# A change to a kernel

A Trainium2 kernel in raw Bass. Each change is traced through the code before it is run; then its result is given, and at the end why.

## The inputs

From the reference program:

~~~python
D_MODEL = 1024
BATCH = 1
SEQ = 2048
DEPTH = 1
GRID_W = 64
Q_BLOCK = 128
ROPE_THETA = 10000.0
EPS = 1e-6
D_MIX = D_MODEL
A_HEAD_DIM = 64
A_WIDTH = D_MIX // 2
A_HEADS = A_WIDTH // A_HEAD_DIM
A_KV_HEADS = 2
B_WIDTH = D_MIX - A_WIDTH
B_V_HEAD_DIM = 128
B_HEADS = B_WIDTH // B_V_HEAD_DIM
B_NOPE_DIM = 64
B_ROPE_DIM = 32
B_QK_DIM = B_NOPE_DIM + B_ROPE_DIM
B_Q_RANK = 384
B_KV_RANK = 256
_SIZES = (
    A_WIDTH,
    A_KV_HEADS * A_HEAD_DIM,
    A_KV_HEADS * A_HEAD_DIM,
    A_WIDTH,
    B_Q_RANK,
    B_KV_RANK,
    B_ROPE_DIM,
    B_WIDTH,
)
N_IN = int(sum(_SIZES))
_SPLITS = tuple(int(v) for v in np.cumsum(_SIZES)[:-1])
kernel_name = "hybrid_gqa_mla_parallel_groups"
_drawn_inputs = setup_inputs
def setup_inputs(seed: int = 0) -> dict:
    key = jax.random.key(seed)
    ks = jax.random.split(key, 16)
    f32 = jnp.float32
    def w(k, shape, fan_in):
        return jax.random.normal(k, shape, f32) * (fan_in ** -0.5)
    def gain(k, shape):
        return 1.0 + 0.02 * jax.random.normal(k, shape, f32)
    return {
        "x": jax.random.normal(ks[0], (BATCH, SEQ, D_MODEL), f32),
        "norm_in": gain(ks[1], (DEPTH, D_MODEL)),
        "w_in": w(ks[2], (DEPTH, D_MODEL, N_IN), D_MODEL),
        "a_q_norm": gain(ks[3], (DEPTH, A_HEAD_DIM)),
        "a_k_norm": gain(ks[4], (DEPTH, A_HEAD_DIM)),
        "b_cq_norm": gain(ks[5], (DEPTH, B_Q_RANK)),
        "b_ckv_norm": gain(ks[6], (DEPTH, B_KV_RANK)),
        "w_uq": w(ks[7], (DEPTH, B_Q_RANK, B_HEADS * B_QK_DIM), B_Q_RANK),
        "w_ukv": w(ks[8], (DEPTH, B_KV_RANK, B_HEADS * (B_NOPE_DIM + B_V_HEAD_DIM)), B_KV_RANK),
        "b_q_norm": gain(ks[9], (DEPTH, B_QK_DIM)),
        "b_k_norm": gain(ks[10], (DEPTH, B_QK_DIM)),
        "w_out": w(ks[11], (DEPTH, D_MIX, D_MODEL), D_MIX),
    }
def setup_inputs(seed=0):
    import zlib
    import numpy as np
    out = dict(_drawn_inputs(seed))
    spreads = {}
    factors = {'norm_in': 8.0,
     'a_q_norm': 8.0,
     'a_k_norm': 8.0,
     'b_cq_norm': 8.0,
     'b_ckv_norm': 8.0,
     'b_q_norm': 8.0,
     'b_k_norm': 8.0}
    for name, (base, spread) in spreads.items():
        noise = np.random.default_rng([zlib.crc32(name.encode()), seed]).standard_normal(out[name].shape)
        drawn = base * np.exp(spread * noise) if base else spread * noise
        out[name] = __import__('jax').numpy.asarray(drawn.astype(out[name].dtype))
    for name, factor in factors.items():
        out[name] = (out[name] * factor).astype(out[name].dtype)
    return out
~~~

## The kernel

This version passes the check below. Parts that the changes do not touch are left out, as marked.

~~~python
# ... lines 1 to 4 stand in the diff
F32 = mybir.dt.float32
F16 = mybir.dt.float16
ALU = mybir.AluOpType
ACT = mybir.ActivationFunctionType
AX = mybir.AxisListType.X
P = 128
SEQ, D = 2048, 1024
EPS = 1e-6
GRID_W, THETA = 64, 10000.0
HA, GA, DA = 8, 2, 64
HB, NOPE, ROPE, DVB = 4, 64, 32, 128
DB = NOPE + ROPE
# ... lines 17 to 19 left out
TILES = SEQ // P
PAIRS = TILES // 2
# ... lines 22 to 44 left out
class Early:
    def __init__(self, region):
# ... lines 47 to 49 left out
        self.ka_hl = [part(g * SEQ, SEQ) for g in range(GA)]
        self.ka_up = [part((GA + g) * SEQ, SEQ) for g in range(GA)]
        self.qa_hh = [part(2 * GA * SEQ + g * QB, QB) for g in range(GA)]
        self.qa_ml = [part(2 * GA * SEQ + (GA + g) * QB, QB) for g in range(GA)]
WS = 64.0
class Output:
    def __init__(self, nc, ctx, region, kept):
        sb = lambda n, s, d=F32: ctx.enter_context(nc.sbuf_tensor("out_" + n, s, d))
        sem = lambda n: ctx.enter_context(nc.semaphore("out_" + n))
# ... lines 59 to 90 left out
def load_g(eng, o, t, h, G):
    eng.dma_start(o.gt[:, h, :], G[t]).then_inc(o.s_g[h], 16)
def load_y(eng, o, t, h, YA, YB):
    for g in range(GA):
        eng.dma_start(o.ya[:, h, g * 4:g * 4 + 4, :], YA[g].rearrange("h t p d -> t p h d")[t]).then_inc(o.s_y[h], 16)
    eng.dma_start(o.yb[:, h], YB.rearrange("h t p d -> t p h d")[t]).then_inc(o.s_y[h], 16)
# ... lines 97 to 99 left out
class Handover:
    def __init__(self, nc, ctx):
        sb = lambda n, s, d=F32: ctx.enter_context(nc.sbuf_tensor("hand_" + n, s, d))
        sem = lambda n: ctx.enter_context(nc.semaphore("hand_" + n))
# ... lines 104 to 113 left out
        self.mx = ctx.enter_context(nc.psum_tensor("hand_mx", [P, 2, QB], F32))
# ... lines 115 to 124 left out
        self.s_vst = sem("v_stored")
# ... lines 126 to 144 left out
def first_max_pair(pe, hand, early, n):
# ... lines 146 to 149 left out
    else:
        pe.wait_ge(hand.s_red, n)
    if n == EARLY_MAX:
        pe.wait_ge(hand.s_kst, PAIRS * KST)
    queries = slice(c // 2, QB, QT)
    for x in range(2):
        k0 = (c % 2 * 2 + x) * QB
        rows, k = (slice(0, 64), early.ka_hl[g]) if x == 0 else (slice(64, 128), early.ka_up[g])
        mm = pe.matmul(hand.mx[:, x, :], early.qa_hh[g][rows, queries], k[rows, k0:k0 + QB], start=True, stop=True)
    mm.then_inc(hand.s_mx, 1)
def first_reduce(dve, hand, n):
# ... lines 161 to 171 stand in the diff
        uq_hi = sb("uq_hi", [P, 3, HB * DB], F16)
        uq_lo = sb("uq_lo", [P, 3, HB * DB], F16)
        ukv_hi = sb("ukv_hi", [P, 2, HB * (NOPE + DVB)], F16)
        ukv_lo = sb("ukv_lo", [P, 2, HB * (NOPE + DVB)], F16)
        gin = sb("gin", [P, KT])
        gcq = sb("gcq", [P, 3])
        gckv = sb("gckv", [P, 2])
        gains = sb("gains", [P, NZ])
        eps = sb("eps", [P, 1])
        xin = sb("xin", [P, D])
        xcol = sb("xcol", [P, KT, P])
# ... lines 183 to 201 left out
        va32 = sb("va32", [P, GA * DA])
        vb32 = sb("vb32", [P, HB, DVB])
        va = sb("va", [P, GA, 2 * DA + 1], F16)
        vb = sb("vb", [P, HB, 2 * DVB + 1], F16)
        g32 = sb("g32", [P, D])
        tq = early.turned
# ... lines 208 to 234 left out
        s_proj = sem("proj_done")
        s_ring = sem("ring_read")
# ... lines 237 to 247 left out
        s_rc = sem("rope_chain")
# ... lines 249 to 256 left out
        s_vst = hand.s_vst
        s_gst = hand.s_gst
        RC = 10
# ... lines 260 to 262 left out
        s_fill = sem("constant_rows_filled")
# ... lines 264 to 270 left out
        s_kta = sem("last_k_hi_turned")
        s_ktd = sem("last_k_lo_turned")
        ORDER = {"cq": 0, "ckv": 1, "aq": 2, "akv": 3, "ag": 4, "uq": 5, "ukv0": 6, "ukv1": 7, "bg": 8}
        T12, T13, T14, T15 = range(TILES - 4, TILES)
        TAIL = [(T13, "cq"), (T13, "ckv"), (T13, "aq"), (T13, "akv"), (T13, "ag"), (T13, "uq"), (T13, "ukv0"), (T13, "ukv1"),
                (T14, "cq"), (T14, "ckv"), (T14, "aq"), (T14, "akv"), (T13, "bg"), (T14, "uq"), (T14, "ukv0"), (T14, "ukv1"),
                (T15, "cq"), (T15, "ckv"), (T15, "akv"), (T15, "aq"), (T14, "ag"), (T15, "uq"), (T15, "ukv0"), (T15, "ukv1"),
                (T14, "bg"), (T15, "ag"), (T15, "bg")]
# ... lines 279 to 289 left out
        trt = trig.rearrange("(t p) c -> t p c", p=P)
        w3 = w_in.rearrange("l (k p) n -> (l p) k n", p=P)
        WORDER = ["cq", "ckv", "uq", "ukv", "aq", "akv", "ag", "bg"]
        pieces, slots, turns = [], [], []
        for name in WORDER:
# ... lines 295 to 300 left out
            elif name == "uq":
                slot, raw = 2, zT[:, 0:9, :].rearrange("p a b -> p (a b)").bitcast(F32)
                pieces.append((raw.rearrange("p (k n) -> p k n", k=3),
                               w_uq.rearrange("l (k p) n -> (l p) k n", p=P), gcq, uq_hi, uq_lo))
            else:
                slot, raw = 3, zT[:, 9:21, :].rearrange("p a b -> p (a b)").bitcast(F32)
                pieces.append((raw.rearrange("p (k n) -> p k n", k=2),
                               w_ukv.rearrange("l (k p) n -> (l p) k n", p=P), gckv, ukv_hi, ukv_lo))
# ... lines 309 to 314 left out
            return slice(0, m) if b == 0 else slice(m, depth[n])
        def loop(eng, first_pair, body):
            first_pair()
            with eng.Fori(1, PAIRS - 2) as i:
                body(i, False)
            body(PAIRS - 2, False)
            body(PAIRS - 1, True)
        def last_tiles(t):
            return isinstance(t, int) and t >= T13
        def keep_k(eng, pr, sem_k):
            for g in range(GA):
                rows = slice(64 * g, 64 * g + 64)
# ... lines 327 to 335 stand in the diff
            def load_cols(t):
                if t > 0:
                    sp.wait_ge(s_xt, t)
                sp.dma_start(xcol[:, :, :], x_cols[t]).then_inc(s_xc, 16)
            def load_w(n):
                raw, src, gain, hi, lo = pieces[n]
                if turns[n] > 0:
                    before = max(m for m in range(n) if slots[m] == slots[n])
                    sp.wait_ge(s_whi, rows_before[before + 1])
                    sp.wait_ge(s_wlo, rows_before[before + 1])
                for b in range(2):
                    sp.dma_start(raw[:, half(n, b), :], src[:, half(n, b), :]).then_inc(s_w[slots[n]][b], 16)
            def load_trig(t):
                sp.dma_start(trg[:, t % 2, :], trt[t]).then_inc(s_trig[t % 2], 16)
            def store_v(t):
                sp.wait_ge(s_vhi, t + 1)
                sp.wait_ge(s_vlo, t + 1)
                sp.dma_start(VA[t], va[:, :, :]).then_inc(s_vst, 16)
                sp.dma_start(VB[t], vb[:, :, :]).then_inc(s_vst, 16)
            def first_pair():
                sp.dma_start(xin[:, :], xt[0]).then_inc(s_x, 16)
                sp.dma_start(gin[:, :], g_in.rearrange("l (k p) -> (l p) k", p=P), allow_slow_non_contiguous=True).then_inc(s_gin, 16)
                sp.dma_start(eye32[:, :], eye).then_inc(s_eye, 16)
# ... lines 359 to 363 left out
                sp.dma_start(gcq[:, :], g_cq.rearrange("l (k p) -> (l p) k", p=P), allow_slow_non_contiguous=True).then_inc(s_const, 16)
                sp.dma_start(gckv[:, :], g_ckv.rearrange("l (k p) -> (l p) k", p=P), allow_slow_non_contiguous=True).then_inc(s_const, 16)
# ... lines 366 to 373 left out
                sp.dma_start(gains[:, :], g_heads.partition_broadcast(P)).then_inc(s_gains, 16)
# ... lines 375 to 383 left out
            def tile(i, h, last):
                t = i * 2 + h
                if t == 2:
                    sp.wait_ge(s_rc, RC)
                    load_trig(2)
                if t + 1 < TILES:
                    sp.wait_ge(s_rc, t * RC)
                    load_trig(t + 1)
                if t + 3 < TILES:
                    load_x(t + 3)
                if t + 2 < TILES:
# ... lines 395 to 402 left out
                if t == T15:
                    sp.wait_ge(s_kta, 1)
                    sp.wait_ge(s_ktd, 1)
# ... lines 406 to 411 left out
            def store_g(t):
                sp.wait_ge(s_ring, turn(t, "bg") + 1)
                sp.dma_start(G[t], g32[:, :]).then_inc(s_gst, 16)
            def first_q():
                for g in range(GA):
                    for s, dsts in ((0, (early.qa_hh[g][0:64, :], early.qa_hh[g][64:128, :])), (1, (early.qa_ml[g][64:128, :],))):
                        src = QA[s].rearrange("(g h) (q two) r t -> g (h q) r two t", g=GA, two=2)[g, 0]
                        for dst in dsts:
                            sp.dma_start(dst.rearrange("r (two t) -> r two t", two=2), src).then_inc(s_q0, 16)
            def store_z(pr):
                keep_k(sp, pr, s_kst)
                for s in range(2):
                    for h2 in range(2):
                        rows = slice(64 * h2, 64 * h2 + 64)
                        sp.dma_start(QA[s].rearrange("(c h) pr r t -> h pr r c t", h=2)[h2, pr],
                                     zT[rows, NCH * s:NCH * s + 4, :]).then_inc(s_zst, 16)
                    sp.dma_start(QBd[s].rearrange("h pr r t -> pr r h t")[pr],
                                 zT[0:DB, NCH * s + 5:NCH * s + 9, :]).then_inc(s_zst, 16)
                    sp.dma_start(KBd[s].rearrange("h pr r t -> pr r h t")[pr],
                                 zT[0:DB, NCH * s + 9:NCH * s + 13, :]).then_inc(s_zst, 16)
            first_pair()
            for t in range(2, TILES):
                tile(t // 2, t % 2, t >= T14)
            sp.wait_ge(s_fill, 2 * GA)
            sp.wait_ge(hand.s_md, 3)
            for r in range(2):
                sp.dma_start(early.qa_ml[0][r:r + 1, :], hand.mpair[:, 0, r, :]).then_inc(hand.s_mr[0], 16)
            store_g(T15)
        def spread_rstd(eng, t):
            eng.wait_ge(s_dx, t + 1)
            eng.dma_start(RS[t], stat[:, t % 2, 2:3]).then_inc(s_rs, 16)
            eng.wait_ge(s_rs, t * 16 - 16)
# ... lines 444 to 451 stand in the diff
                pool.memset(z[:, CBQ:].rearrange("p (h d) -> p h d", d=P)[:, :, DB:], 0.0).then_inc(s_ones, 1)
            spread_rstd(pool, 2)
            pool.wait_ge(s_whi, rows_before[-1])
            pool.wait_ge(s_wlo, rows_before[-1])
            for g in range(GA):
                pool.memset(early.ka_up[g][0:64, :], ONE).then_inc(s_fill, 1)
# ... lines 458 to 465 stand in the diff
                act.activation(junk[:, 0:D], xin[:, :], ACT.Square, accum_out=st[:, 0:1]).then_inc(s_ax, 1)
                act.wait_ge(s_ax, t * 2 + 1)
                if not (isinstance(t, int) and t < 4):
                    act.wait_ge(s_rs, t * 16 - 48)
                act.activation(st[:, 1:2], st[:, 0:1], ACT.Sqrt, bias=eps[:, :], scale=1.0 / D).then_inc(s_ax, 1)
            def x_hi(t, h):
                act.wait_ge(s_xs, t + 1)
                if not early_x(t):
                    act.wait_ge(s_proj, turn(t - 2, "bg") + 1)
                act.activation(xT[:, h, 0], xcol[:, :, :], ACT.Copy).then_inc(s_xh, 1)
            def evac(t, name, cols, *pairs, func=ACT.Copy):
                act.wait_ge(s_proj, turn(t, name) + 1)
                for dst, src in pairs:
                    last = act.activation(dst, src(ring[bank(t, name)][:, cols]), func)
                last.then_inc(s_ring, 1)
            def z_hi(t, h):
                act.wait_ge(s_rc, t * RC + RC)
# ... lines 483 to 521 left out
            def latent_stat(t, h):
                ls = lstat[:, h, :]
                act.wait_ge(s_ring, turn(t, "ckv") + 1)
# ... lines 525 to 550 left out
            def heads_sq(t, h):
                act.wait_ge(s_ring, turn(t, "ukv1") + 1)
                if not zero(t):
                    act.wait_ge(s_hsum, t * 2)
                if isinstance(t, int) and t == T15:
# ... lines 556 to 559 left out
            def last_k_sq():
                act.wait_ge(s_ring, turn(T15, "akv") + 1)
# ... lines 562 to 565 left out
            def k14_hi():
                act.wait_ge(s_rc, T14 * RC + 9)
# ... lines 568 to 571 left out
            def last_k_turned():
# ... lines 573 to 575 left out
                act.activation(zT[:, 4, :], turned_hi[:, 5:7, :].rearrange("p b t -> p (b t)"), ACT.Copy).then_inc(s_kta, 1)
            def v_hi(t):
                if zero(t):
                    act.wait_ge(s_ones, 2)
                else:
                    act.wait_ge(s_vst, t * 32)
                act.activation(va[:, :, DA:2 * DA], va32[:, :].rearrange("p (g d) -> p g d", d=DA), ACT.Copy)
                act.activation(vb[:, :, DVB:2 * DVB], vb32[:, :, :], ACT.Copy).then_inc(s_vhi, 1)
            def heads_dev(t):
                act.wait_ge(s_hsum, t * 2 + 2)
                na = 8 if isinstance(t, int) and t == T15 else 10
# ... lines 587 to 641 left out
            def tile(i, h, last):
# ... lines 643 to 657 left out
                elif h == 0:
# ... lines 659 to 663 left out
                    x_hi(T15, 1)
                    gate(T13, "bg")
                else:
                    akv_out(T15, 1)
                    last_k_sq()
                    aq_out(T15, 1)
                    last_k_dev()
                    k14_hi()
                    latents_turned(T15)
# ... lines 673 to 675 left out
                up_out(t, h)
                if last and h == 1:
                    last_k_turned()
                heads_sq(t, h)
                v_hi(t)
                heads_dev(t)
                if not last_tiles(t):
                    gate(t, "bg")
            loop(act, first_pair, lambda i, last: [tile(i, h, last) for h in range(2)])
            gate(T14, "bg")
            z_move(T14, 0, PAIRS - 1, 0, 4, (0, 1, 2, 3))
# ... lines 687 to 694 stand in the diff
            def x_scale(t, h):
                dve.wait_ge(s_xc, t * 16 + 16)
                if early_x(t):
                    dve.wait_ge(s_rsp, t + 1)
                    rows = rsp[:, t, :]
                else:
                    dve.wait_ge(s_rsb[h], (t - h) * 8)
                    rows = rsb[:, h, :]
                dve.tensor_tensor(xcol[:, :, :], xcol[:, :, :], rows.unsqueeze(1).to_broadcast([P, KT, P]), ALU.mult).then_inc(s_xs, 1)
            def x_lo(t, h):
                dve.wait_ge(s_xh, t + 1)
# ... lines 706 to 727 left out
            def last_k_turned():
# ... lines 729 to 731 left out
                dve.tensor_copy(zT[:, NCH + 4, :], turned_lo[:, 5:7, :].rearrange("p b t -> p (b t)")).then_inc(s_ktd, 1)
# ... lines 733 to 755 left out
            def heads_sum(t):
# ... lines 757 to 759 left out
                na = 8 if isinstance(t, int) and t == T15 else 10
# ... lines 761 to 766 left out
            def scale_heads(t, h, n_max=()):
                na = 8 if isinstance(t, int) and t == T15 else 10
                Rh = R[h]
                dve.wait_ge(s_hdev, t + 1)
                refine(((0, na, DA), (10, 18, DB)), s_rc, t * RC)
# ... lines 772 to 774 left out
                dve.tensor_tensor(rb, rb, rstat[:, 2, 10:18].unsqueeze(2).to_broadcast([P, 8, DB]), ALU.mult).then_inc(s_rc, 1)
                if n_max:
                    first_reduce(dve, hand, n_max[0])
                dve.wait_ge(s_rc, t * RC + 5)
                if zero(t):
                    dve.wait_ge(s_gains, 16)
                if na == 8:
                    dve.tensor_tensor(Rh[:, 0:CAK], Rh[:, 0:CAK], gains[:, 0:CAK], ALU.mult)
                    dve.tensor_tensor(Rh[:, CBQ:], Rh[:, CBQ:], gains[:, CBQ:], ALU.mult).then_inc(s_rc, 1)
                else:
                    dve.tensor_tensor(Rh[:, :], Rh[:, :], gains[:, :], ALU.mult).then_inc(s_rc, 1)
# ... lines 786 to 811 left out
            def rotation(t, h):
                na = 8 if isinstance(t, int) and t == T15 else 10
# ... lines 814 to 835 left out
            def rotate_heads(t, h, n_max=()):
                parts, tr = rotation(t, h), trg[:, h, :]
                dve.wait_ge(s_rc, t * RC + 6)
# ... lines 839 to 841 left out
                rotate_cross(parts, tr).then_inc(s_rc, 1)
                if n_max:
                    first_reduce(dve, hand, n_max[1])
                dve.wait_ge(s_rc, t * RC + 7)
                rotate_along(parts, tr).then_inc(s_rc, 1)
# ... lines 847 to 849 left out
                dve.wait_ge(s_rc, t * RC + 8)
                rotate_add(parts).then_inc(s_rc, 1)
                if not n_max:
                    dve.wait_ge(s_rc, t * RC + 9)
                    if not zero(t):
                        dve.wait_ge(s_zh, t)
                    dve.transpose(tq, R[h][:, :]).then_inc(s_rc, 1)
# ... lines 857 to 862 left out
            def last_k_chain():
                rk = R[1][:, CAK:CBQ].rearrange("p (h d) -> p h d", d=DA)
                parts, tr = ((rk, T2[:, CAK:CBQ].rearrange("p (h d) -> p h d", d=DA), GA, 0, 64),), trg[:, 1, :]
                dve.wait_ge(s_kdev, 1)
                refine(((8, 10, DA),), s_kc, 0)
                dve.tensor_tensor(rk, rk, rstat[:, 2, 8:10].unsqueeze(2).to_broadcast([P, GA, DA]), ALU.mult).then_inc(s_kc, 1)
# ... lines 869 to 871 left out
                dve.wait_ge(s_trig[1], (T15 - 1) * 8 + 16)
# ... lines 873 to 953 left out
            def last_pair(h):
                t = T14 + h
                latent_rstd(t, h)
                if h == 0:
                    x_scale(T15, 1)
# ... lines 959 to 962 left out
                    x_lo(T15, 1)
                    z_move(T13, 1, PAIRS - 2, quadrants=(0, 1, 2))
                else:
                    latent_lo(T15, 1)
                    rotate_heads(T14, 0)
                    latents_turned(T15)
                    last_k_sum()
                    k14_lo()
                    last_k_chain()
                    last_k_lo()
                    z_lo(T14, 0)
                    z_move(T14, 0, PAIRS - 1, 5, NCH, (0, 1, 2))
                    last_k_turned()
                heads_sum(t)
                v_lo(t)
# ... lines 978 to 985 stand in the diff
            def project(t, name, w, piece, steps, new, n_max={}):
                ring_t = ring[bank(t, name)]
                if not (early_x(t) and turn(t, name) < 3):
                    pe.wait_ge(s_ring, turn(t, name) - 2)
                for k, terms in enumerate(steps):
                    if new:
                        weights(piece, k)
                    for m, (a, b) in enumerate(terms):
                        last = pe.matmul(ring_t[:, 0:w], a, b, start=(k == 0 and m == 0),
                                         stop=(k == len(steps) - 1 and m == len(terms) - 1))
                    if k in n_max:
                        first_max_pair(pe, hand, early, n_max[k])
                last.then_inc(s_proj, 1)
# ... lines 999 to 1021 left out
            def turn_k():
                pe.wait_ge(s_lth, TILES)
                pe.wait_ge(s_ltl, TILES)
# ... lines 1025 to 1065 left out
            def tile(i, h, last):
# ... lines 1067 to 1073 left out
                if isinstance(t, int):
                    first_max_pair(pe, hand, early, 3 * (t - T12))
                proj_in(t, h, "aq", False)
                if isinstance(t, int):
                    first_max_pair(pe, hand, early, 3 * (t - T12) + 1)
# ... lines 1079 to 1081 left out
                if isinstance(t, int):
                    first_max_pair(pe, hand, early, 3 * (t - T12) + 2)
# ... lines 1084 to 1086 left out
            def last_pair(h):
# ... lines 1088 to 1092 left out
                    proj_in(T14, 0, "akv", False)
                    turn_latents(T14)
                    proj_in(T13, 1, "bg", False)
                else:
                    proj_in(T15, 1, "akv", False)
                    proj_in(T15, 1, "aq", False)
                    turn_latents(T15)
                    proj_in(T14, 0, "ag", False)
                up(t, False)
                if h == 1:
                    turn_k()
            loop(pe, first_pair, lambda i, last: [tile(i, h, last) for h in range(2)])
# ... lines 1105 to 1110 stand in the diff
    return isinstance(t, int) and t < 2
class Freed:
    def __init__(self, ph, pl, vas, st, s_pv, s_exp, turns, steps):
        flat = lambda b, n: b[:, 4 * n:4 * n + 4, :, :].rearrange("p n b q -> p (n b q)")
        self.res = flat(ph, 1).bitcast(F32).rearrange("p (h c) -> p h c", h=2)
        self.xr = vas[:, 0:4 * D].bitcast(F32).rearrange("p (h c) -> p h c", h=2)
        self.po = [[st[:, b, c, :] for c in range(2)] for b in range(2)]
        self.s_pv, self.s_exp = s_pv, s_exp
        self.pv_grouped = (turns - 1) * steps + 2 * steps // 3
        self.exp_all = turns * steps
def output_stage(nc, ctx, o, free, x, YA, YB, G, out):
    sem = lambda n: ctx.enter_context(nc.semaphore("p3_" + n))
# ... lines 1123 to 1136 left out
    def loop(eng, body):
        for h in range(2):
            body(h, h, 0, True, False)
        with eng.Fori(1, PAIRS - 1) as i:
            for h in range(2):
                body(i * 2 + h, h, i, False, False)
        for h in range(2):
            body(TILES - 2 + h, h, PAIRS - 1, False, True)
    def sync(sp, store_last_y):
        sp.wait_ge(free.s_pv, free.pv_grouped)
        for t in range(2):
            sp.dma_start(xr[:, t, :], xt[t]).then_inc(s_x[t], 16)
        def tile(t, h, i, first, last):
            if first and h == 0:
                store_last_y()
            if last and h == 1:
                for c in range(2):
                    cols = slice(c * 512, (c + 1) * 512)
                    sp.wait_ge(s_res, t * 2 + c + 1)
                    sp.dma_start(ot[t][:, cols], res[:, h, cols]).then_inc(s_out[h], 16)
                return
            sp.wait_ge(s_res, t * 2 + 2)
            sp.dma_start(ot[t], res[:, h, :]).then_inc(s_out[h], 16)
            if not last:
                sp.dma_start(xr[:, h, :], xt[t + 2]).then_inc(s_x[h], 16)
        for t in range(TILES):
            tile(t, t % 2, t // 2, t < 2, t >= TILES - 2)
        for h in range(2):
            sp.wait_ge(s_out[h], PAIRS * 16 + h * 16)
    def scalar(act):
        def silu(t, h, i):
            act.wait_ge(s_g[h], i * 16 + 16)
            act.activation(gt[:, h, :], gt[:, h, :], ACT.Silu).then_inc(s_sg, 1)
        def y_moves(t, h, first):
            act.wait_ge(s_yl, t + 1)
            if not first:
                act.wait_ge(s_po, t * 2 - 2)
            for dst, src in o.moves(h, (2, 3)):
                end = act.activation(dst, src, ACT.Copy)
            end.then_inc(s_yta, 1)
        def tile(t, h, i, first, last):
            if not first:
                act.wait_ge(s_ytr, t + 1)
                act.wait_ge(s_ytd, t - 1)
                act.activation(yh[:, h, :], yt32[:, h, :], ACT.Copy).then_inc(s_yh, 1)
            if first and h == 1:
                y_moves(t, h, True)
                act.wait_ge(o.s_yst, SEQ // QB * HB * 48)
            if not first and not (last and h == 1):
                silu(t + 1, 1 - h, i if h == 0 else i + 1)
            if not first:
                y_moves(t, h, False)
            if not last and not (first and h == 0):
                load_g(act, o, t + 2, h, G)
                load_y(act, o, t + 2, h, YA, YB)
        loop(act, tile)
    def vector(dve):
# ... lines 1194 to 1213 left out
        def residual(t, h, i, early):
            for c in range(2):
# ... lines 1216 to 1218 left out
                if not early:
# ... lines 1220 to 1239 left out
        residual(TILES - 1, 1, PAIRS - 1, False)
    def tensor(pe):
        def tile(t, h, i, first, last):
            pe.wait_ge(s_ytd, t + 1)
            pe.wait_ge(s_yta, t + 1)
            for c in range(2):
                if first and h == 0:
                    pe.wait_ge(o.s_win, (c + 1) * KT * 16)
                if not first:
                    pe.wait_ge(s_res, t * 2 - 3 + c)
                for k in range(KT):
                    pe.matmul(po[h][c][:, :], yT[:, h, 0, k, :], w[c][:, 0, k, :], start=k == 0, stop=False)
                    pe.matmul(po[h][c][:, :], yT[:, h, 0, k, :], w[c][:, 1, k, :], start=False, stop=False)
                for k in range(KT):
                    mm = pe.matmul(po[h][c][:, :], yT[:, h, 1, k, :], w[c][:, 0, k, :], start=False, stop=k == KT - 1)
                mm.then_inc(s_po, 1)
# ... lines 1256 to 1262 stand in the diff
    N32, NP = 4, 12
    MPAIRS = 8
    LEAD = 11
    PV_HALVES = [1, 2, 1, 2, 2, 1, 3, 2] + [3, 2, 3, 3, 2, 2, 3, 3] + [2, 2, 2, 2, 1, 1, 2, 1]
    PV_CARRY = 9
    COPY_AT = {5: -1, 11: 0, 18: 1}
    DVE_HI = (5, 11, 18)
    DVE_HI_LAST = (5, 11, 14, 18, 21)
    W_HI_AT, W_HI_FIRST, W_LO_AT, W_LO_LAST = 11, 19, 22, 13
    KW = 2 * QB
    with ExitStack() as ctx:
        sb = lambda n, s, d=F32: ctx.enter_context(nc.sbuf_tensor("p2_" + n, s, d))
        ps = lambda n, s, d=F32: ctx.enter_context(nc.psum_tensor("p2_" + n, s, d))
        sem = lambda n: ctx.enter_context(nc.semaphore("p2_" + n))
        ka_hl, ka_up = early.ka_hl, early.ka_up
        qa_hh, qa_ml = early.qa_hh, early.qa_ml
        vas_all = sb("vas", [P, TILES * GA * (2 * DA + 1)], F16)
        vas = vas_all[:, :].rearrange("p (t g c) -> p t g c", t=TILES, g=GA)
# ... lines 1281 to 1285 left out
        vbs = sb("vbs", [P, TILES, 2 * DVB + 1], F16)
# ... lines 1287 to 1321 left out
        def lo_done(eng, i, s, b):
            eng.wait_ge(s_lo if b == 0 else s_lop, i * HALF + s + 1)
        def dve_steps(i):
            return DVE_HI_LAST if isinstance(i, int) and i == N - 1 else DVE_HI
        def hi_done(eng, i, s):
# ... lines 1327 to 1330 left out
            if s in turn_hi:
                eng.wait_ge(s_hid, i * len(DVE_HI) + dve_before + 1)
            else:
                eng.wait_ge(s_hi, i * (HALF - len(DVE_HI)) + s - dve_before + 1)
        def rows_done(eng, i, pos):
            eng.wait_ge(s_mr[pos], (i + 1) * (32 if UNITS[pos][1] == "a" else 64))
        def unit_of(i, pos, act_on, first):
            if pos < 0:
                if not first:
                    act_on(i - 1, 2, False)
            else:
                act_on(i, pos, first and pos == 0)
        def loop(eng, body):
            body(0, True, False)
            with eng.Fori(1, N - 1) as i:
                body(i, False, False)
            body(N - 1, False, True)
        turned = [acc[:, b, :].bitcast(F16).rearrange("p (c t) -> p c t", c=8) for b in range(2)]
        free = Freed(ph, pl, vas_all, st, s_pv, s_exp, N, HALF)
        out_sync, out_scalar, out_vector, out_tensor = output_stage(nc, ctx, o, free, x, YA, YB, G, out)
# ... lines 1351 to 1356 stand in the diff
                    for s, dsts in ((0, (qa_hh[g][0:64, :], qa_hh[g][64:128, :])), (1, (qa_ml[g][64:128, :],))):
                        src = QA[s].rearrange("(g h) (q two) r t -> g (h q) r two t", g=GA, two=2)[g, i]
                        for dst in dsts:
                            sp.dma_start(dst.rearrange("r (two t) -> r two t", two=2), src).then_inc(s_q[pos], 16)
                else:
                    for dst, s, r0, r1 in ((qb_1[0:96, :], 0, 0, 96), (qb_1[96:128, :], 0, 0, 32),
                                           (qb_2[0:64, :], 0, 32, 96), (qb_2[64:128, :], 1, 0, 64),
                                           (qb_3[0:32, :], 1, 64, 96), (qb_3[64:96, :], 1, 64, 96)):
                        src = QBd[s].rearrange("h (q two) r t -> (h q) r two t", two=2)[i]
                        sp.dma_start(dst.rearrange("r (two t) -> r two t", two=2), src[r0:r1]).then_inc(s_q[pos], 16)
            def load_kb(h):
                for dst, s, r0, r1 in ((kb_1[0:96, :], 0, 0, 96), (kb_1[96:128, :], 1, 0, 32),
                                       (kb_2[0:64, :], 1, 32, 96), (kb_2[64:128, :], 0, 0, 64),
                                       (kb_3[0:32, :], 0, 64, 96), (kb_3[64:96, :], 0, 64, 96)):
                    src = KBd[s, h].rearrange("pr r t -> r pr t")[r0:r1]
                    sp.dma_start(dst.rearrange("r (pr t) -> r pr t", pr=PAIRS), src).then_inc(s_kb, 16)
            def load_bm(i, h):
                sp.dma_start(kb_m[:, :].rearrange("r (pr t) -> r pr t", pr=PAIRS),
                             KBd[0, h].rearrange("pr r t -> r pr t")).then_inc(s_bm, 16)
                sp.dma_start(qb_m[:, :].rearrange("r (two t) -> r two t", two=2),
                             QBd[0].rearrange("h (q two) r t -> (h q) r two t", two=2)[i]).then_inc(s_bm, 16)
            def load_vb(h):
                sp.dma_start(vbs[:, :, :], VB.rearrange("t p h c -> h p t c")[h]).then_inc(s_vb, 16)
            def store_y(i, pos):
                sp.wait_ge(s_y, y_before(i, pos) + (2 if pos < 2 else 1))
                g, kind = UNITS[pos]
                if kind == "a":
                    sp.dma_start(YA[g].rearrange("h (q j) p d -> (h q) p j d", j=QT)[i], yout[:, pos % 2, :, 0:DA]).then_inc(s_yst, 16)
                else:
                    sp.dma_start(YB.rearrange("h (q j) p d -> (h q) p j d", j=QT)[i], yout[:, pos % 2, :, :]).then_inc(s_yst, 16)
# ... lines 1387 to 1395 left out
            def store_last(half, c0):
                for dst, c in ((KBd, 9), (QBd, 5)):
                    sp.dma_start(dst[half].rearrange("h pr r t -> pr r h t")[PAIRS - 1],
                                 hand.zT[0:DB, c0 + c:c0 + c + 4, :]).then_inc(hand.s_zst, 16)
            def store_last_q(half, c0):
                for h2 in range(2):
                    rows = slice(64 * h2, 64 * h2 + 64)
                    sp.dma_start(QA[half].rearrange("(c h) pr r t -> h pr r c t", h=2)[h2, PAIRS - 1],
                                 hand.zT[rows, c0:c0 + 4, :]).then_inc(hand.s_zst, 16)
            sp.wait_ge(hand.s_vst, TILES * 32)
            sp.dma_start(vas[:, :, :, :], VA.rearrange("t p g c -> p t g c")).then_inc(s_va, 16)
# ... lines 1407 to 1412 left out
            w_rows = w_out.rearrange("l (k p) n -> (l p) k n", p=P)
# ... lines 1414 to 1419 left out
            for i in range(N):
# ... lines 1421 to 1431 left out
                if not more:
                    sp.wait_ge(s_yst, i * 48 - 48)
                    sp.wait_ge(hand.s_gst, TILES * 16)
                    for t in range(2):
                        load_g(sp, o, t, t, G)
                        load_y(sp, o, t, t, YA, YB)
# ... lines 1438 to 1455 left out
                if more:
                    max_rows(i + 1, 0)
                    sp.wait_ge(s_st, i * HALF + HALF)
                    load_q(i + 1, 2)
                    load_kb((i + 1) // NQ)
                place_piece(i)
                if more:
                    load_piece(i + 1)
            sp.wait_ge(o.s_yg, 2)
            load_g(sp, o, 2, 0, G)
            load_y(sp, o, 2, 0, YA, YB)
# ... lines 1467 to 1472 stand in the diff
                w = DA if kind == "a" else DVB
                pool.wait_ge(s_acc, u + 1)
                if kind == "a":
                    pool.tensor_tensor(ysum[:, :, 0:w], acc_sb[:, :, 0:DA], acc_sb[:, :, DA:2 * DA], ALU.add).then_inc(s_y, 1)
                    src = ysum[:, :, 0:w]
                    pool.wait_ge(s_y, y_before(i, pos) + 1)
                else:
                    src = acc_sb[:, :, 0:w]
                pool.wait_ge(s_rden, u + 1)
                if not first:
                    pool.wait_ge(s_yst, u * 16)
                pool.tensor_tensor(yout[:, pos % 2, :, 0:w], src, rden[:, :].unsqueeze(2).to_broadcast([P, QT, w]),
                                   ALU.mult).then_inc(s_y, 1)
            def lo(i, s, first):
                n = i * HALF + s
                hi_done(pool, i, s)
                if not (first and s < NP):
                    pool.wait_ge(s_pv, n + 1 - NP)
                pool.tensor_tensor(pl[:, s % NP, 1, :], p32[:, s % N32, QB:], ph[:, s % NP, 1, :], ALU.subtract).then_inc(s_lop, 1)
            def body(i, first, last):
                for s in range(HALF):
                    lo(i, s, first)
                    if s in COPY_AT:
                        unit_of(i, COPY_AT[s], unit, first)
            pool.memset(kb_3[32:34, :], ONE).then_inc(s_const, 1)
            pool.memset(kb_3[96:98, :], ONE).then_inc(s_const, 1)
            pool.wait_ge(s_const, 2)
            loop(pool, body)
# ... lines 1501 to 1506 stand in the diff
                    act.wait_ge(s_y, y_before(i, pos))
                act.activation(acc_sb[:, :, :].rearrange("p (b j) c -> p b j c", b=2), accv, ACT.Copy).then_inc(s_acc, 1)
            def step(i, s, first):
                n = i * HALF + s
                scale = float(1.0 / np.sqrt(DA if UNITS[s // STEPS][1] == "a" else DB))
                act.wait_ge(s_st, n + 1)
                if not (first and s < N32):
                    lo_done(act, i, s - N32, 0)
                    lo_done(act, i, s - N32, 1)
                act.activation(p32[:, s % N32, :], st[:, s % 2, :, :].rearrange("p a b -> p (a b)"), ACT.Exp,
                               scale=scale).then_inc(s_exp, 1)
# ... lines 1518 to 1546 left out
            act.wait_ge(hand.s_zta, TILES - 1)
            act.wait_ge(hand.s_ztd, TILES - 1)
# ... lines 1549 to 1558 left out
                act.wait_ge(o.s_g[0], 32)
                act.activation(o.gt[:, 0, :], o.gt[:, 0, :], ACT.Silu).then_inc(o.s_sg, 1)
            def y_moves():
                act.wait_ge(o.s_yl, 1)
                for dst, src in o.moves(0, (2, 3)):
                    end = act.activation(dst, src, ACT.Copy)
                end.then_inc(o.s_yta, 1)
            loop(act, body)
            y_moves()
            copy_acc(N - 1, 2, False)
            silu_second()
            high(1)
# ... lines 1571 to 1576 stand in the diff
                dve.tensor_reduce(part[:, e // MPAIRS % 3, 2 * c:2 * c + 2], mx[:, :, :], AX, ALU.max).then_inc(s_red, 1)
            def max_done(i, upos, start):
                pos, u = upos % 3, i * 3 + upos
                dve.wait_ge(s_red, (u + 1) * MPAIRS)
                dve.tensor_reduce(rowmax[:, :], part[:, pos, :].rearrange("p (j k) -> p j k", k=4), AX, ALU.max).then_inc(s_md, 1)
                if not start:
                    rows_done(dve, i + upos // 3 - 1, pos)
                dve.wait_ge(s_md, u * 3 + 1)
                dve.tensor_scalar(mpair[:, pos, 0, :], rowmax[:, :], -1.0 / ONE, None, ALU.mult).then_inc(s_md, 1)
                dve.wait_ge(s_md, u * 3 + 2)
                dve.scalar_tensor_tensor(out=mpair[:, pos, 1, :], in0=rowmax[:, :], scalar=-1.0 / ONE,
                                         in1=mpair[:, pos, 0, :], op0=ALU.mult, op1=ALU.subtract).then_inc(s_md, 1)
# ... lines 1589 to 1649 left out
            dve.tensor_reduce(part[:, 1, 2:4], mx[:, :, :], AX, ALU.max).then_inc(s_red, 1)
            dve.wait_ge(hand.s_zh, TILES)
            dve.tensor_tensor(head_columns(hand.zl), head_rows(hand.R1), head_columns(hand.zh), ALU.subtract).then_inc(hand.s_zl, 1)
            dve.wait_ge(hand.s_zha, 1)
            dve.tensor_tensor(hand.zl[:, 0:CAK], hand.R1[:, 0:CAK], hand.zh[:, 0:CAK], ALU.subtract).then_inc(hand.s_zla, 1)
            loop(dve, body)
            lo(N - 1, HALF - 1, False)
            y_moves()
            gate(1)
            turn(1)
            denominator(N - 1, 2, False)
# ... lines 1661 to 1666 stand in the diff
                if not start:
                    pe.wait_ge(s_red, i * HALF + e)
                if c == 0:
                    loaded(i + pos // 3, pos % 3)
                queries = slice(c // 2, QB, QT)
                for x in range(2):
                    k0 = (c % 2 * 2 + x) * QB
                    keys = slice(k0, k0 + QB)
                    if kind == "a":
                        rows, k = (slice(0, 64), ka_hl[g]) if x == 0 else (slice(64, 128), ka_up[g])
                        mm = pe.matmul(mx[:, x, :], qa_hh[g][rows, queries], k[rows, keys], start=True, stop=True)
# ... lines 1678 to 1714 left out
            def pv(i, v, first):
# ... lines 1716 to 1731 left out
                for j in range(QT):
                    hi, lo = ph[:, slot, b, j * P:(j + 1) * P], pl[:, slot, b, j * P:(j + 1) * P]
                    a = accv[:, j // 2, j % 2, :]
                    new, end = t == 0 and j % 2 == 0, t == TILES - 1
# ... lines 1736 to 1744 left out
            def body(i, first, last):
                v = -PV_CARRY
                for s in range(HALF):
# ... lines 1748 to 1752 left out
                    for _ in range(PV_HALVES[s]):
# ... lines 1754 to 1764 left out
            def turn_hi():
                pe.wait_ge(hand.s_zh, TILES)
                turn_heads(0, 0, DB, latent_heads(hand.zh)).then_inc(hand.s_turn, 1)
            def turn_lo():
                pe.wait_ge(hand.s_zl, TILES)
# ... lines 1770 to 1782 left out
def layer(nc, x, x_cols, w_in, w_uq, w_ukv, g_in, g_cq, g_ckv, g_heads, trig, eye, w_out, out):
    dram = lambda n, s, d=F16: nc.dram_tensor("scratch_" + n, s, d, kind="Internal").ap()
    QA = dram("qa", [2, HA, PAIRS, DA, 2 * P])
    QBd = dram("qb", [2, HB, PAIRS, DB, 2 * P])
    KBd = dram("kb", [2, HB, PAIRS, DB, 2 * P])
    VA = dram("va", [TILES, P, GA, 2 * DA + 1])
    VB = dram("vb", [TILES, P, HB, 2 * DVB + 1])
    G = dram("g", [TILES, P, D], F32)
    RS = dram("rs", [TILES, P], F32)
    YA = dram("ya", [GA, HB, TILES, P, DA], F32)
    YB = dram("yb", [HB, TILES, P, DVB], F32)
    with ExitStack() as ctx:
# ... lines 1795 to 1803 stand in the diff
    a = {k: np.ascontiguousarray(v) for k, v in inputs.items()}
    heads = [a["a_q_norm"]] * HA + [a["a_k_norm"]] * GA + [a["b_q_norm"]] * HB + [a["b_k_norm"]] * HB
    named = {
        "x": a["x"], "x_cols": np.ascontiguousarray(a["x"].reshape(TILES, P, KT, P).transpose(0, 3, 2, 1)), "w_in": a["w_in"], "w_uq": a["w_uq"], "w_ukv": a["w_ukv"], "g_in": a["norm_in"],
        "g_cq": a["b_cq_norm"], "g_ckv": a["b_ckv_norm"], "g_heads": np.concatenate(heads, axis=1).reshape(NZ),
        "trig": rope_tables(), "eye": np.eye(P, dtype=np.float32), "w_out": a["w_out"],
    }
    nc = _bacc.Bacc("TRN2", target_bir_lowering=False, num_devices=1)
    arrays, args = {}, []
    for name, v in named.items():
        arrays[f"in_{name}"] = v
        args.append(nc.dram_tensor(f"in_{name}", v.shape, mybir.dt.from_np(v.dtype), kind="ExternalInput").ap())
# ... lines 1816 to 1819 left out
~~~

## The check

Each version is built for the chip and then run in the instruction-level simulator with its race detector on. The run must end, and the outputs must be finite and agree with the reference within bounds. A version can fail by a data race, a semaphore race, a deadlock, NaN or inf, wrong values, a read of memory that it has not written, or a refusal by the build. The simulator fills memory that was never written with NaN and refuses most reads of bytes that still belong to an earlier tile. The race detector takes semaphore waits and drains, with what follows from them, as order. Queue order serves between TensorE's matmuls and transposes, except in the row-tile case below; on another engine it does not order a compute instruction's write after an earlier compute instruction's read, whatever the distance. It also counts as data races, when nothing orders them, two engines on one PSUM bank and 32-partition quadrant, reads included; two matmuls from different row tiles of one tiling mode into one bank and quadrant; and two Pool instructions in which different Q7 cores both read or both write the same 16 partitions, the cores being counted from each operand's start partition. A wait on an engine's compute instruction covers its earlier compute instructions. Most reads of SBUF or PSUM bytes last written under another tensor's name are refused, padding included.

## Change 1, to the kernel above

~~~diff
--- before.py
+++ after.py
@@ -1,4 +1,5 @@
 from contextlib import ExitStack
+from dataclasses import dataclass
 import numpy as np
 import concourse.bass as bass
 from concourse import mybir
@@ -161,11 +162,11 @@
     g, c = FIRST_MAX[n]
     dve.wait_ge(hand.s_mx, n + 1)
     dve.tensor_reduce(hand.part[:, g, 2 * c:2 * c + 2], hand.mx[:, :, :], AX, ALU.max).then_inc(hand.s_red, 1)
-def phase1(nc, early, hand, x, x_cols, w_in, w_uq, w_ukv, g_in, g_cq, g_ckv, g_heads, trig, eye, RS, QA, QBd, KBd, VA, VB, G):
+def phase1(nc, outer, early, hand, x, x_cols, w_in, w_uq, w_ukv, g_in, g_cq, g_ckv, g_heads, trig, eye, RS, QA, QBd, KBd, VA, VB, G):
     with ExitStack() as ctx:
         sb = lambda n, s, d=F32: ctx.enter_context(nc.sbuf_tensor("p1_" + n, s, d))
         ps = lambda n, s, d=F32: ctx.enter_context(nc.psum_tensor("p1_" + n, s, d))
-        sem = lambda n: ctx.enter_context(nc.semaphore("p1_" + n))
+        sem = lambda n: outer.enter_context(nc.semaphore("p1_" + n))
         w_hi = sb("w_hi", [P, KT, NIN], F16)
         w_lo = sb("w_lo", [P, KT, NIN], F16)
         w_raw = early.raw
@@ -327,9 +328,7 @@
                 for c, dsts in ((4, (early.ka_hl[g][0:64, :], early.ka_up[g][64:128, :])), (NCH + 4, (early.ka_hl[g][64:128, :],))):
                     for dst in dsts:
                         eng.dma_start(dst.rearrange("r (pr t) -> r pr t", pr=PAIRS)[:, pr, :], zT[rows, c, :]).then_inc(sem_k, 16)
-        block = ctx.enter_context(nc.Block())
-        @block.sync
-        def _(sp):
+        def sync(sp):
             def load_x(t):
                 sp.wait_ge(s_ax, t * 2)
                 sp.dma_start(xin[:, :], xt[t]).then_inc(s_x, 16)
@@ -444,8 +443,7 @@
             if t > 3:
                 eng.wait_ge(s_xs, t - 1)
             eng.dma_start(rsb[:, t % 2, :], RS[t].partition_broadcast(P)).then_inc(s_rsb[t % 2], 16)
-        @block.gpsimd
-        def _(pool):
+        def gpsimd(pool):
             pool.memset(va[:, :, 2 * DA:2 * DA + 1], 1.0).then_inc(s_ones, 1)
             pool.memset(vb[:, :, 2 * DVB:2 * DVB + 1], 1.0).then_inc(s_ones, 1)
             for z in (zh, zl):
@@ -458,8 +456,7 @@
                 pool.memset(early.qa_ml[g][0:64, :], 0.0).then_inc(s_fill, 1)
             for t in range(3, TILES):
                 spread_rstd(pool, t)
-        @block.scalar
-        def _(act):
+        def scalar(act):
             def x_stat(t, h):
                 st = stat[:, h, :]
                 act.wait_ge(s_x, t * 16 + 16)
@@ -687,8 +684,7 @@
             act.activation(junk[:, 0:1], eps[:, :], ACT.Exp)
             gate(T15, "ag")
             gate(T15, "bg")
-        @block.vector
-        def _(dve):
+        def vector(dve):
             def x_rstd(t, h):
                 dve.wait_ge(s_ax, t * 2 + 2)
                 dve.reciprocal(stat[:, h, 2:3], stat[:, h, 1:2]).then_inc(s_dx, 1)
@@ -978,8 +974,7 @@
                 scale_heads(t, h, (EARLY_MAX,) if h == 1 else ())
             loop(dve, first_pair, lambda i, last: [tile(i, h, last) for h in range(2)])
             rotate_heads(T15, 1, (EARLY_MAX + 1, EARLY_MAX + 2, EARLY_MAX + 3))
-        @block.tensor
-        def _(pe):
+        def tensor(pe):
             def weights(piece, k):
                 pe.wait_ge(s_whi, rows_before[WORDER.index(piece)] + k + 1)
                 pe.wait_ge(s_wlo, rows_before[WORDER.index(piece)] + k + 1)
@@ -1105,6 +1100,26 @@
             proj_in(T14, 0, "bg", False)
             proj_in(T15, 1, "ag", False, {5: EARLY_MAX})
             proj_in(T15, 1, "bg", False, {0: EARLY_MAX + 1, 3: EARLY_MAX + 2, 6: EARLY_MAX + 3})
+        def operands_free(eng):
+            eng.wait_ge(s_fill, 2 * GA)
+            eng.wait_ge(s_proj, TILES * 9)
+            eng.wait_ge(s_ring, TILES * 9)
+            eng.wait_ge(s_rc, T15 * RC + 9)
+            eng.wait_ge(s_vst, TILES * 32)
+        def banks_free(eng):
+            eng.wait_ge(s_ring, TILES * 9)
+            eng.wait_ge(s_kta, 1)
+            eng.wait_ge(s_ktd, 1)
+        return First(sync, gpsimd, scalar, vector, tensor, operands_free, banks_free)
+@dataclass
+class First:
+    sync: object
+    gpsimd: object
+    scalar: object
+    vector: object
+    tensor: object
+    operands_free: object
+    banks_free: object
 def zero(t):
     return isinstance(t, int) and t == 0
 def early_x(t):
@@ -1256,7 +1271,7 @@
         pe.wait_ge(free.s_exp, free.exp_all)
         loop(pe, tile)
     return sync, scalar, vector, tensor
-def phase2(nc, early, hand, o, x, QA, QBd, KBd, VA, VB, YA, YB, G, w_out, out):
+def phase2(nc, first_stage, early, hand, o, x, QA, QBd, KBd, VA, VB, YA, YB, G, w_out, out):
     STEPS = 8
     HALF = 3 * STEPS
     N = SEQ // QB * HB
@@ -1351,6 +1366,8 @@
         block = ctx.enter_context(nc.Block())
         @block.sync
         def _(sp):
+            first_stage.sync(sp)
+            first_stage.operands_free(sp)
             def load_q(i, pos):
                 g, kind = UNITS[pos]
                 if kind == "a":
@@ -1467,6 +1484,8 @@
             out_sync(sp, lambda: store_y(N - 1, 2))
         @block.gpsimd
         def _(pool):
+            first_stage.gpsimd(pool)
+            first_stage.operands_free(pool)
             def unit(i, pos, first):
                 u = i * 3 + pos
                 kind = UNITS[pos][1]
@@ -1501,6 +1520,8 @@
             unit(N - 1, 2, False)
         @block.scalar
         def _(act):
+            first_stage.scalar(act)
+            first_stage.operands_free(act)
             def copy_acc(i, pos, first):
                 act.wait_ge(s_pv, i * HALF + pos * STEPS + STEPS)
                 if not first:
@@ -1571,6 +1592,7 @@
             out_scalar(act)
         @block.vector
         def _(dve):
+            first_stage.vector(dve)
             def reduce(i, e):
                 c = e % MPAIRS
                 dve.wait_ge(s_mx, i * HALF + e + 1)
@@ -1661,6 +1683,8 @@
             out_vector(dve)
         @block.tensor
         def _(pe):
+            first_stage.tensor(pe)
+            first_stage.banks_free(pe)
             def max_pair(i, e, start):
                 pos, c = e // MPAIRS, e % MPAIRS
                 g, kind = UNITS[pos % 3]
@@ -1795,9 +1819,9 @@
         region = ctx.enter_context(nc.sbuf_tensor("early", [P, 2 * KT * 512 * 2], F16))
         early = Early(region[:, :])
         hand = Handover(nc, ctx)
-        phase1(nc, early, hand, x, x_cols, w_in, w_uq, w_ukv, g_in, g_cq, g_ckv, g_heads, trig, eye, RS, QA, QBd, KBd, VA, VB, G)
+        first = phase1(nc, ctx, early, hand, x, x_cols, w_in, w_uq, w_ukv, g_in, g_cq, g_ckv, g_heads, trig, eye, RS, QA, QBd, KBd, VA, VB, G)
         o = Output(nc, ctx, region[:, :], hand.kept)
-        phase2(nc, early, hand, o, x, QA, QBd, KBd, VA, VB, YA, YB, G, w_out, out)
+        phase2(nc, first, early, hand, o, x, QA, QBd, KBd, VA, VB, YA, YB, G, w_out, out)
 def kernel(**inputs):
     import concourse.bacc as _bacc
     from concourse.bass_utils import run_bass_kernel_spmd as _run
~~~

### Trace

1. Hunks in order.
 - `from dataclasses import dataclass`: Python only.
 - `phase1` takes `outer`, and its semaphores enter `outer`. The `p1_` SBUF and PSUM tensors stay on the inner `ExitStack`.
 - The phase-1 `Block` goes. Its five bodies become `sync`, `gpsimd`, `scalar`, `vector` and `tensor`.
 - `operands_free` (waits on `s_fill`, `s_proj`, `s_ring`, `s_rc`, `s_vst`), `banks_free` (`s_ring`, `s_kta`, `s_ktd`) and `First` are new.
 - `phase2` takes `first_stage`. Each engine first issues its phase-1 body. SP, Pool and ACT then call `operands_free`, PE calls `banks_free`, and DVE calls nothing.
 - `layer` passes the new arguments.

2. Names. `return First(...)` runs at call time, and `class First` stands at module level by then. The parameters of `phase1` and `phase2` match the calls in `layer`, with `ctx` as `outer`. `first_stage` does not collide with the `first` argument of `unit` or `body`. The names close.

3. Storage lifetime. The `p1_` tensors leave their context before the bodies issue instructions on them. The addresses are fixed by then, and the phase-2 tensors reuse them, as they did before. Whether the builder objects to a handle used after its context closes is not printed. Semaphores survive too, so that a later phase cannot reuse their numbers while still live. `outer.enter_context` does that. The core has 256 semaphores, of which some are reserved. The printed names stay below that, though the full list is left out.

4. Can the new thresholds be reached? `ORDER` has 9 entries, so 16 tiles give 144 turns. `project` increments `s_proj` once per turn and `evac` or `gate` increments `s_ring` once. `store_g(T15)` already waits for `turn(T15,"bg") + 1`, the last turn, so 144. `RC = 10` and T15 is 15, so the `s_rc` wait is 159. `rotate_heads(T15, 1, n_max)` waits for 156, increments, waits for 157, increments, waits for 158, increments: 159. The transpose, which would make 160, is skipped because `n_max` is set. `s_vst` gets 2×16 per tile: 512. `s_fill` gets two per group: 4. `s_kta` and `s_ktd` get 1 each. Every threshold is exact and reachable.

5. Is there a cycle? PE issues all its projections before `banks_free`. ACT issues both closing gates before `operands_free`. DVE issues its last rotation without any new wait. SP waits for `s_md` of 3 inside phase 1, but that body already completed in a block of its own, so its increments come from phase-1 bodies. No engine waits for another engine's phase-2 instruction while still in phase 1. No deadlock follows.

6. Do SP, Pool and ACT write over live bytes? PE reads of `w_hi`, `xT` and `uq_hi` end with `s_proj` 144. ACT accesses end with its final gate, `s_ring` 144. DVE accesses end with the last `s_rc` increment, and a wait on an engine's compute instruction covers its earlier compute instructions. Pool's memsets precede `s_fill` 4 or are consumed. In `spread_rstd`, `eng.wait_ge(s_rs, t * 16 - 16)` holds for the DMA just issued, since the count starts at tile 2. The `rsb` load is consumed by `x_scale`. `va` and `vb` are read by stores counted by `s_vst`. For example `pool.memset(kb_3[32:34, :], ONE)` follows all five waits.

7. One reader is not on that list: `sp.dma_start(G[t], g32[:, :])` for T15, counted by `s_gst`. Could a phase-2 tensor be written on those 4 KiB meanwhile? Earlier stores are not in question; only this last one can be in flight. The only printed `s_gst` wait in phase 2 is `sp.wait_ge(hand.s_gst, TILES * 16)` in the last trip. Which tensor lies over `g32` rests on declarations left out at lines 183 to 201 and 1281 to 1321. Whether the removed block end waited for outstanding DMAs is not printed either. The suspicion stays open, neither shown nor refuted.

8. DVE without a guard. Its first phase-2 work is a `dve.tensor_reduce` of `mx` behind a wait for `s_mx`. PE increments that after `banks_free`, hence after `s_ring` 144 and all PE work. So ACT and PE reads of old bytes are ordered before it. `lo` on DVE needs `hi_done`, which for the first step comes from ACT after `operands_free`, so writes to `pl` are safe, DVE's own reads included through `s_rc` 159. `hand.part` and `hand.mpair` lie outside the reused storage. The start of the DVE body at lines 1589 to 1649 is only partly printed.

9. PSUM. PE's first write into a reused ring bank follows `banks_free`. ACT's bank reads end with `s_ring` 144. The turned-key reads end with `turned_hi[:, 5:7, :]` counted by `s_kta` and `turned_lo[:, 5:7, :]` counted by `s_ktd`. Those are the late readers not counted by the ring, and earlier `latents_turned` reads on the same engines precede them. `hand.mx` is guarded by `s_red`, as in `pe.wait_ge(hand.s_red, n)`. No bank has two engines at once.

10. PE lacks `s_fill`. Who orders the memsets of `ka_up[g][0:64]` and `qa_ml` before PE reads them? SP's `sp.wait_ge(s_fill, 2 * GA)` precedes the DMA that increments `s_mr[0]`, and the first real scores need those maximum rows. All four fills are ahead of that DMA, group 1 included. Phase-1 maxima read `ka_up` rows 64 to 128 only. This closes, save that the PE wait itself (`loaded` and the row wait) is left out.

11. DRAM. `VA` and `VB` loads follow `s_vst` 512. `G` loads follow `s_gst`. `QA` and `KBd` loads follow stores counted by `s_zst`, whose waits are partly left out. Those DMA counters were needed across a block end as well, since completion is known only from the full semaphore count.

12. Weighing. The thresholds are exact, no cycle appears, and each reused PSUM bank and each visible SBUF reuse has a covering wait. The riskiest new access is a phase-2 write over phase-1 operands with no barrier, closed by `eng.wait_ge(s_proj, TILES * 9)` and the four waits around it. The open items are the last `g32` store and hidden DVE start lines, which would show as a data race. The forecast is that the version passes.

Verdict before the run: it passes the check (chance of passing: 66 in 100).

### Result

The version passed the check.

## Why change 1 passed

A near version failed with a data race:

~~~text
RaceCondition: Serialization hazard (Pool instruction with Q7 core 2 writing SBUF partitions 32-47 then Pool instruction with Q7 core 0 writing SBUF partitions 32-47): the earlier instruction is Pool instruction #14 and engine Pool is only synchronized with Pool instructions through #8 when the current instruction issues; two Q7 cores both reading, or both writing, the same 16 SBUF partitions at the same time can corrupt data and hang the Pool engine (seen on trn2 hardware). Make the Pool engine wait for the earlier instruction's completion before it issues the current one.
Earlier instruction:
[cut]
~~~

From that version to this one:

~~~diff
--- before.py
+++ after.py
@@ -1102,4 +1102,5 @@
             proj_in(T15, 1, "bg", False, {0: EARLY_MAX + 1, 3: EARLY_MAX + 2, 6: EARLY_MAX + 3})
         def operands_free(eng):
+            eng.wait_ge(s_fill, 2 * GA)
             eng.wait_ge(s_proj, TILES * 9)
             eng.wait_ge(s_ring, TILES * 9)
~~~

The place most easily broken is where Pool runs from phase 1 straight into phase 2, with the old block boundary gone. The last phase-1 compute lines are `pool.memset(early.ka_up[g][0:64, :], ONE)` and `pool.memset(early.qa_ml[g][0:64, :], 0.0)`. They start at partition 0, so Q7 core 2 writes partitions 32-47. Pool's first printed phase-2 compute line is `pool.memset(kb_3[32:34, :], ONE)`. It starts at partition 32, so core 0 writes there. The bytes may differ; the hazard is two cores writing the same 16 partitions.

`eng.wait_ge(s_fill, 2 * GA)` keeps it right. Four fills raise `s_fill` to 4, and Pool waits for 4 in `operands_free`, before the `kb_3` memsets. The near version lacks exactly this line. Its message names core 2 then core 0 writing 32-47, with Pool synchronized only through #8 when #14 still counts. The instruction text is cut, but both Pool bodies are printed: only the first `kb_3` memset starts at partition 32, and only the fills raise the semaphore in the added wait, so the pair is a fill and that memset. The other waits do not make Pool wait for its own fills.

The rule comes from the message and the check's text. The Trainium skill's GPSIMD page agrees that consecutive Pool instructions are no barrier between Q7 cores. Before the change a separate phase-1 block ended ahead of these memsets; that version passes with no Pool wait on `s_fill`, so the block's end must have ordered them.

On a chip. No chip run of this version is shown, and a pass in the simulator leaves that open.

The trace in hindsight. The forecast was right. Step 6 decided it on the right line: it saw that `pool.memset(kb_3[32:34, :], ONE)` follows all five waits, `s_fill` among them. It asked only about live bytes, though, and never counted Q7 cores from the start partitions 0 and 32, so the hazard which that wait prevents went unnamed. Step 12 then gave `eng.wait_ge(s_proj, TILES * 9)` as the closing line, with the rest "around it". The recounts hold: 16×9 = 144, 15×10+9 = 159, 16×32 = 512, 4 fills.



The pass settles step 7's open `g32` store and the hidden DVE start only in the simulator. Steps 3, 7, 8, 10 and 11 leaned on left-out lines and said so.

To carry over. When two blocks are merged so that Pool runs on without the boundary, compare the start partitions of its last and first compute instructions. Where different Q7 cores would write the same 16 partitions, look for a wait by Pool on the semaphore of the earlier instruction or of a later compute instruction of Pool, or for a drain between the two.
